# A change to a kernel

A Trainium2 kernel in raw Bass. Each change is traced through the code before it is run; then its result is given, and at the end why.

## The inputs

From the reference program:

~~~python
D_MODEL = 1024
BATCH = 1
SEQ = 256
DEPTH = 1
A_HEADS = 4
A_HEAD_DIM = 128
IDX_HEADS = 8
IDX_DIM = 64
TOPK_MAX = 256
B_HEADS = 4
B_KEY_DIM = 128
B_VAL_DIM = 128
B_CHUNK = 64
C_HEADS = 4
C_Q_RANK = 384
C_KV_RANK = 256
C_NOPE = 128
C_ROPE = 64
C_V = 128
ROPE_THETA = 10000.0
REL_BUCKETS = 32
REL_MAX_DIST = 128
D_FF = -(-8 * D_MODEL // (3 * 256)) * 256
QBLOCK = 128
EPS = 1e-6
N_BRANCH = 3
NEG_BIG = -1e30
LB_FLOOR = 1e-30
A_WIDTH = A_HEADS * A_HEAD_DIM
B_WIDTH = B_HEADS * B_VAL_DIM
C_WIDTH = C_HEADS * C_V
IN_SPLITS = (A_HEADS * A_HEAD_DIM, A_HEAD_DIM, A_HEAD_DIM,
             IDX_HEADS * IDX_DIM, IDX_DIM, IDX_HEADS,
             B_HEADS * B_KEY_DIM, B_HEADS * B_KEY_DIM,
             B_HEADS * B_VAL_DIM, B_HEADS * B_VAL_DIM,
             C_Q_RANK, C_KV_RANK, C_ROPE,
             N_BRANCH * D_MODEL)
IN_COLS = sum(IN_SPLITS)
PLE_DIM = 256
HEAD_DIM = 64
FOX_HEADS = 8
SB_HEADS = 8
FOX_WIDTH = FOX_HEADS * HEAD_DIM
D_FF_2 = 2816
def setup_inputs(seed=0):
    out = dict(first_inputs(seed))
    for name, value in second_inputs(seed + 1).items():
        if name != "x":
            out[name + "_2"] = value
    return out
def setup_inputs(seed=0):
    import zlib
    import numpy as np
    out = dict(_drawn_inputs(seed))
    spreads = {}
    factors = {'mla_q_norm': 8.0,
     'mla_kv_norm': 8.0,
     'hgrn_out_norm': 8.0,
     'attn_norm': 3.34,
     'ffn_norm': 5.05,
     'final_norm': 2.706,
     'ffn1_norm_2': 2.786,
     'forget_bias_2': 45.888,
     'q_norm_2': 8.0,
     'k_norm_2': 8.0,
     'ffn2_norm_2': 3.329,
     'ple_norm_2': 54.144}
    for name, (base, spread) in spreads.items():
        noise = np.random.default_rng([zlib.crc32(name.encode()), seed]).standard_normal(out[name].shape)
        drawn = base * np.exp(spread * noise) if base else spread * noise
        out[name] = __import__('jax').numpy.asarray(drawn.astype(out[name].dtype))
    for name, factor in factors.items():
        out[name] = (out[name] * factor).astype(out[name].dtype)
    return out
~~~

## The kernel

This version passes the check below. Parts that the changes do not touch are left out, as marked.

~~~python
from contextlib import ExitStack
import numpy as np
import concourse.bass as bass
from concourse import mybir
F32 = mybir.dt.float32
F32R = mybir.dt.float32r
I32 = mybir.dt.int32
ACT = mybir.ActivationFunctionType
ALU = mybir.AluOpType
AX = mybir.AxisListType
P = 128
T = 256
NT = T // P
D = 1024
KD = D // P
FF = 2816
KF = FF // P
A_H, B_H, C_H = 4, 4, 4
# ... lines 19 to 22 left out
FOX_H, HD = 8, 64
# ... lines 24 to 41 left out
for _n, _c in VEC_SIZES:
    VEC[_n] = _at
# ... lines 44 to 84 left out
def stream_plan():
# ... lines 86 to 88 left out
        tiles.extend((name, i, cols, half) for i in range(n))
    full = 2 * KD * P
    add("w_projT_a", 3, full, full // 2)
# ... lines 92 to 101 left out
    add("w_out1", 4, full, full // 2)
    add("w_gu0", KF, full, full // 2)
    add("w_dn0", 16, KF * P // 2, 6 * P)
    add("w_gu1", KF, full, full // 2)
    add("w_dn1", 16, KF * P // 2, 6 * P)
# ... lines 107 to 111 left out
    add("w_out2", 4, full, full // 2)
    add("w_gu2", KF, full, full // 2)
    add("w_dn2", 16, KF * P // 2, 6 * P)
    add("w_pg", 4, full, full // 2)
    add("w_pp", 1, full, full // 2)
    return tiles, first
TILES, FIRST = stream_plan()
BLOCKS, ENDS = {}, {}
def plan_blocks():
    n = 0
    g = FIRST
    plan = [("kpe_ik", 2, lambda i: 0), ("iq", 4, lambda i: 1 + i // 2), ("avw", 2, lambda i: 3),
            ("projT_b", 14, lambda i: 4 + i // 2), ("bq", 4, lambda i: g["w_projT_c"] + i // 2),
            ("bi", 2, lambda i: g["w_bi"] + 1), ("bg", 4, lambda i: g["w_projT_d"] + i // 2),
            ("gates1a", 8, lambda i: g["w_gates1a"] + i // 2),
            ("q_c", 6, lambda i: g["w_qb"] + i // 3), ("kv_c", 6, lambda i: g["w_kvb"]),
            ("gates1b", 16, lambda i: g["w_gates1b"] + i // 2), ("up1", 24, lambda i: g["w_up1"] + i // 4),
            ("out1", 8, lambda i: g["w_out1"] + i // 2),
            ("gu0", 44, lambda i: g["w_gu0"] + i // 2), ("dn0", 8, lambda i: g["w_dn0"] + 2 * i + 1),
            ("gu1", 44, lambda i: g["w_gu1"] + i // 2), ("dn1", 8, lambda i: g["w_dn1"] + 2 * i + 1),
            ("fvl", 4, lambda i: g["w_fvl"] + 1), ("qk2", 16, lambda i: g["w_qk2"] + i // 2),
            ("sv", 2, lambda i: g["w_sv"] + 1), ("gates2", 16, lambda i: g["w_gates2"] + i // 2),
            ("up2", 16, lambda i: g["w_up2"] + i // 4), ("out2", 8, lambda i: g["w_out2"] + i // 2),
            ("gu2", 44, lambda i: g["w_gu2"] + i // 2), ("dn2", 8, lambda i: g["w_dn2"] + 2 * i + 1),
            ("pgp", 16, lambda i: g["w_pg"] + i // 2 if i < 8 else g["w_pp"])]
    for name, count, end in plan:
        BLOCKS[name] = n
        for i in range(count):
            ENDS[n + i] = end(i)
        n += count
    return n
# ... lines 143 to 148 stand in the diff
        for _ in range(n):
            o.append(("tile", tile[0]))
            tile[0] += 1
    def steps(*names):
        o.extend(("step", s) for s in names)
    def phase(name, n):
        assert FIRST[name] == tile[0], (name, tile)
        o.append(("ffn" if "gu" in name or "dn" in name else "tiles", name))
        tile[0] += n
    steps("norm0", "distances")
    tiles(1); steps("bound0", "drel", "mask0")
    tiles(1); steps("idx00", "bound1", "bias0", "mask1")
    tiles(1); steps("idx01", "tables", "bias1", "mask2")
    tiles(1); steps("top_a0", "idx10", "bias2", "mask3")
    tiles(1); steps("top_b0", "idx11", "bias3", "mask4")
    tiles(1); steps("top_c0", "bias4", "mask5")
    tiles(1); steps("top_d0", "bias5")
    tiles(1); steps("top_a1")
    tiles(1); steps("input_squares", "top_b1")
    tiles(1); steps("mla_norm", "top_c1")
    tiles(1); steps("top_d1", "decay_a")
# ... lines 170 to 194 left out
    phase("w_gu0", KF); phase("w_dn0", 16)
    steps("norm2")
    phase("w_gu1", KF); phase("w_dn1", 16)
# ... lines 198 to 220 left out
    phase("w_gu2", KF); phase("w_dn2", 16)
    steps("norm6", "split_p")
    tiles(5)
    assert tile[0] == len(TILES), tile
# ... lines 225 to 238 left out
def build(nc, a, out_t):
    with ExitStack() as ctx:
        sems = {}
        def S(name):
            if name not in sems:
                sems[name] = ctx.enter_context(nc.semaphore(name))
            return sems[name]
# ... lines 246 to 258 left out
        tmp = fixed("tmp", (4, T))
# ... lines 260 to 291 left out
        av = arena("av", 9216, (NT, P))
# ... lines 293 to 303 left out
        bi = arena("bi", 19728, (NT, B_H * P))
# ... lines 305 to 347 left out
        hid = arena("hid", 0, (KF, 2 * T), F32R)
# ... lines 349 to 354 left out
        fv = arena("fv", 4096, (NT, FOX_H * HD))
        sv = arena("sv", 5120, (NT, FOX_H * HD))
# ... lines 357 to 373 left out
        s_pt0 = arena("s_pt0", 26944, (4, T))
        s_pt1 = arena("s_pt1", 27968, (4, P))
        s_keep1 = arena("s_keep1", 28480, (4 * (P + 1),))
        s_keep2 = s_keep
        n2sq = arena("n2sq", 17920, (8, T))
        n2r = arena("n2r", 19968, (8, T))
        praw = arena("praw", 16384, (2, T))
        ps = arena("ps", 16896, (2, 2 * T), F32R)
        pg = arena("pg", 0, (KD, T))
        pp = arena("pp", 2048, (2, T))
        acc = [ctx.enter_context(nc.psum_tensor(f"acc{i}", [P, 512], F32)) for i in range(4)]
        area_a = ctx.enter_context(nc.psum_tensor("area_a", [P, 4, T], F32))
        area_t = ctx.enter_context(nc.psum_tensor("area_t", [P, 4, T], F32))
        def keys(tt):
            return P * (tt + 1)
        def queries(tt):
            return slice(P * tt, P * tt + P)
        def cols(h):
            return slice(64 * (h % 2), 64 * (h % 2) + 64)
        HEAD_OF_SLOT = (0, 2, 1, 3)
        def heads4(v, n):
# ... lines 395 to 402 stand in the diff
            return VEC[{"norm0": "attn_norm", "norm1": "ffn_norm", "norm4": "mix_norm", "norm5": "ffn2_norm",
                        "norm6": "ple_norm"}[step]]
        def late_gain(step, k):
            c = 96 if step == "norm2" else norm_of(step)
            return (st if step == "norm2" else vec)[:, c + k:c + k + 1]
        SUMMED = {"norm1": "out1", "norm2": "dn0", "norm4": "dn1", "norm5": "out2", "norm6": "dn2"}
        SUMMED_NORMS = list(SUMMED)
        SQUARED = {BLOCKS[b] + k: (SUMMED_NORMS.index(n), k) for n, b in SUMMED.items() for k in range(KD)}
        VALUE_NORMS = ["norm0", "norm4"]
        RESIDUAL_OF = {s: (SUMMED[s], BLOCKS[SUMMED[s]]) for s in LATE_NORMS}
        LATE_BLOCK = {b + k: (s, k) for s, (_, b) in RESIDUAL_OF.items() for k in range(KD)}
        HS_BEFORE = {FIRST[n]: KD * i for i, n in enumerate(
            ("w_projT_a", "w_gu0", "w_gu1", "w_fvl", "w_gu2", "w_pg"))}
        MS_BEFORE = {FIRST[n]: KD * i for i, n in enumerate(("w_out1", "w_out2"))}
        ONE = {BLOCKS[b] + k for b, c in (("kpe_ik", 2), ("iq", 4), ("projT_b", 14), ("bq", 4), ("bg", 4),
                                         ("gates1a", 8), ("q_c", 6), ("kv_c", 4), ("gates1b", 16), ("up1", 24),
                                         ("out1", 8), ("qk2", 16), ("gates2", 16), ("up2", 16), ("out2", 8),
                                         ("pgp", 16)) for k in range(c)}
        ONE |= {BLOCKS[b] + k for b in ("dn0", "dn1", "dn2") for k in (3, 7)}
        GATED = {BLOCKS[b] + k: u + k for b, c, u in (("up1", 24, 0), ("up2", 16, 24)) for k in range(c)}
        block = ctx.enter_context(nc.Block())
        @block.sync
        def _(sp):
# ... lines 426 to 432 left out
            sp.dma_start(raw[:, 0, 0:TILES[0][2]], a["w_projT_a"][0]).then_inc(S("w_loaded0"), 16)
# ... lines 434 to 440 left out
            sp.dma_start(raw[:, 1, 0:TILES[1][2]], a["w_projT_a"][1]).then_inc(S("w_loaded1"), 16)
# ... lines 442 to 445 left out
            def load_run(name, count):
                g0 = FIRST[name]
                n = TILES[g0][2]
                with sp.Fori(0, count // 2) as i:
                    for j in range(2):
                        load(a[name][i * 2 + j], j, n, i * 4 + 2 * (g0 + j) - 2)
# ... lines 452 to 458 left out
            for g, (name, i, n, _) in enumerate(TILES):
                if name[2:4] in ("gu", "dn"):
                    if name not in done:
                        done.add(name)
                        load_run(name, KF if "gu" in name else 16)
                    if name == "w_gu0" and i == KF - 1:
                        sp.wait_ge(S("block_freed"), BLOCKS["gu0"] + 1)
                        sp.dma_start(fb[:], a["forget_bias"].partition_broadcast(P)).then_inc(S("fb_loaded"), 16)
                    if name == "w_gu2" and i == KF - 1:
# ... lines 468 to 479 left out
        def _(pe):
# ... lines 481 to 486 left out
            def block_t(slot, c0, n_k, n, h, k0=0, first=True, last=True, one=None):
                bank = acc[n % 4]
                for k in range(n_k):
                    c = c0 + k * P
                    if n in ONE if one is None else one:
# ... lines 492 to 504 left out
            def block_n(slot, c0, pitch, width, n_k, n, h, tt, k0=0, first=True, last=True):
                out = acc[n % 4][:, 0:width]
# ... lines 507 to 516 left out
            def first_tile(g, n):
# ... lines 518 to 520 left out
                src = (ms1 if TILES[g][0] == "w_out1" else ms2) if mixed else hs
                for k in range(KD):
# ... lines 523 to 526 left out
                    for b in range(2):
                        c = (b * KD + k) * P
                        if n in ONE:
                            m = one_region(acc[(n + b) % 4], whi[:, g % 2, c:c + P], wlo[:, g % 2, c:c + P],
                                           src[:, k, :], k == 0, k == KD - 1)
                        else:
                            mm(acc[(n + b) % 4][:, :], whi[:, g % 2, c:c + P], src[:, k, :], k == 0, False)
                            m = mm(acc[(n + b) % 4][:, 0:T], wlo[:, g % 2, c:c + P], src[:, k, 0:T], False,
                                   k == KD - 1)
                        if k == KD - 1:
                            m.then_inc(S("block_done"), 1)
# ... lines 538 to 559 left out
            def tile(g):
                name, i, _, _ = TILES[g]
                slot = g % 2
                first_of = {"w_projT_a": (BLOCKS["kpe_ik"], 2), "w_projT_b": (BLOCKS["projT_b"], 2),
                            "w_projT_c": (BLOCKS["bq"], 2), "w_projT_d": (BLOCKS["bg"], 2),
                            "w_gates1a": (BLOCKS["gates1a"], 2),
                            "w_gates1b": (BLOCKS["gates1b"], 2), "w_out1": (BLOCKS["out1"], 2),
                            "w_qk2": (BLOCKS["qk2"], 2), "w_gates2": (BLOCKS["gates2"], 2),
                            "w_out2": (BLOCKS["out2"], 2), "w_pg": (BLOCKS["pgp"], 2)}
                if (g in HS_BEFORE or g in MS_BEFORE) and name != "w_fvl":
                    first_tile(g, first_of[name][0])
                    if name == "w_pg":
                        square_sums("norm6")
                elif name in first_of:
                    n0, per = first_of[name]
                    for b in range(per):
# ... lines 576 to 578 left out
                        src = {"w_out1": ms1, "w_out2": ms2}.get(name, hs)
                        block_t(slot, b * KD * P, KD, n, src).then_inc(S("block_done"), 1)
                elif name in ("w_up1", "w_up2"):
# ... lines 582 to 584 left out
                    for b in range(4):
# ... lines 586 to 588 left out
                        block_t(slot, b * 4 * P, 4, n, src[i // 2]).then_inc(S("block_done"), 1)
                elif name == "w_avw":
                    n0 = BLOCKS["avw"]
                    bank_free(n0 + 1)
                    for half in range(2):
                        half_ready(g, half)
                        for tt in range(NT):
                            m = block_n(slot, half * 4 * AVW, AVW, AVW, 4, n0 + tt, hs, tt, 4 * half,
                                        half == 0, half == 1)
                            if half:
                                m.then_inc(S("block_done"), 1)
                elif name in ("w_bi", "w_sv"):
# ... lines 601 to 603 left out
                    for half in range(2):
                        half_ready(g, half)
                        for tt in range(NT):
                            m = block_n(slot, half * 1024, 512, 512, 2, n0 + tt, hs, tt, 4 * i + 2 * half,
                                        i == 0 and half == 0, i == 1 and half == 1)
                            if half and i:
                                m.then_inc(S("block_done"), 1)
                    if i == 0:
                        m.then_inc(S("part_done"), 1)
                elif name == "w_fvl":
# ... lines 614 to 616 left out
                    for half in range(2):
                        half_ready(g, half)
                        pe.wait_ge(S("hs_lo"), HS_BEFORE[FIRST[name]] + 4 * i + 2 * half + 2)
# ... lines 620 to 626 left out
                    else:
                        m.then_inc(S("block_done"), 4)
                elif name == "w_qb":
                    if i == 0:
                        pe.wait_ge(S("mla_split"), 1)
                    for b in range(3):
# ... lines 633 to 635 left out
                        block_t(slot, b * 3 * P, 3, n, cqs).then_inc(S("block_done"), 1)
                elif name == "w_kvb":
                    for b in range(4):
# ... lines 639 to 641 left out
                        block_t(slot, b * 2 * P, 2, n, ckvs).then_inc(S("block_done"), 1)
                    half_ready(g, 1)
                    for tt in range(NT):
                        n = BLOCKS["kv_c"] + 4 + tt
                        bank_free(n)
                        block_n(slot, 1024, 512, 512, 2, n, ckvs, tt).then_inc(S("block_done"), 1)
                elif name == "w_pp":
                    pe.wait_ge(S("p_split"), 2)
                    for b in range(KD):
                        n = BLOCKS["pgp"] + 8 + b
                        bank_free(n)
                        half_ready(g, b // 4)
                        block_t(slot, b * 2 * P, 2, n, ps).then_inc(S("block_done"), 1)
                else:
                    raise AssertionError(name)
            def gate_up(f):
                g0, n0 = FIRST[f"w_gu{f}"], BLOCKS[f"gu{f}"]
                first_tile(g0, n0)
                square_sums(("norm1", "norm2", "norm5")[f])
                for b in range(2):
                    bank_free(n0 + 2 + b)
                    half_ready(g0 + 1, b)
                    block_t((g0 + 1) % 2, b * KD * P, KD, n0 + 2 + b, hs).then_inc(S("block_done"), 1)
                with pe.Fori(1, KF // 2) as i:
                    for j in range(2):
                        for b in range(2):
                            pe.wait_ge(S("block_freed"), i * 4 + (n0 + 2 * j + b - 3))
                            pe.wait_ge(S("w_lo"), i * 4 + (2 * (g0 + j) + b + 1))
                            block_t((g0 + j) % 2, b * KD * P, KD, n0 + 2 * j + b, hs).then_inc(S("block_done"), 1)
            def down(f):
                g0, n0 = FIRST[f"w_dn{f}"], BLOCKS[f"dn{f}"]
                half = KF // 2
                with pe.Fori(0, 2) as i:
                    for o in range(4):
                        n, g = n0 + o, g0 + 2 * o
                        pe.wait_ge(S("block_freed"), i * 4 + (n - 3))
                        for part in range(2):
                            pe.wait_ge(S("hid_lo"), KF * f + half * (part + 1))
# ... lines 680 to 683 left out
                            m.then_inc(S("block_done" if part else "part_done"), 1)
            def have(*blocks):
                pe.wait_ge(S("block_freed"), max(blocks) + 1)
# ... lines 687 to 745 left out
            def step(name):
# ... lines 747 to 781 left out
                elif name == "dsa_o":
                    attend(name, d_pt0, d_pt1, lambda c, h: av[:, c, :], "dsa_t1", None)
# ... lines 784 to 821 left out
                elif name == "hgrn_o":
                    pe.wait_ge(S("hgrn_merged"), 9)
                    o = take(name)
                    for h in range(B_H):
                        for tt in range(NT):
                            v = slice(P * h, P * h + P)
                            m = mm(o[:, h, queries(tt)], bi[:, tt, v], h0[:, h, queries(tt)], True, tt == 0)
                            if tt:
                                m = mm(o[:, h, queries(1)], bi[:, 0, v], h1[:, h, :], False, True)
# ... lines 831 to 874 left out
                elif name.startswith(("fox_o", "sb_o")):
                    fox = name[0] == "f"
                    hg = int(name[-1])
                    v = fv if fox else sv
# ... lines 879 to 882 left out
            for kind, what in ORDER:
# ... lines 884 to 887 left out
                elif "gu" in what:
# ... lines 889 to 896 left out
        SUM_DEST = {}
        def dest(first, views):
            for k, v in enumerate(views):
                SUM_DEST[BLOCKS[first] + k if isinstance(first, str) else first + k] = v
# ... lines 901 to 912 left out
        dest("gates2", [gates2[:, k, :] for k in range(16)])
        dest("up2", [mixed2[:, k, :] if k < KD else up2[:, k % 4, :] for k in range(16)])
        dest("pgp", [pg[:, k, :] for k in range(8)] + [pp[:, k % 2, :] for k in range(8)])
        RESIDUAL = {BLOCKS[b] + k: (k, 1.0 if b in ("out1", "dn0") or b == "out2" else 0.5)
                    for b in ("out1", "dn0", "dn1", "out2", "dn2") for k in range(KD)}
        ENDING = {}
        for n_, g_ in ENDS.items():
            ENDING.setdefault(g_, []).append(n_)
        @block.scalar
        def _(act):
            def fn(out, in_, f, **kw):
                return nc.scalar.activation(out, in_, f, **kw)
            def link(ins):
                link.n += 1
                ins.then_inc(S("act_step"), 1)
                act.wait_ge(S("act_step"), link.n)
            link.n = 0
            flat = lambda v: v.rearrange("p a b -> p (a b)")
            def split_high(g, half):
                if g >= len(TILES):
                    return
# ... lines 934 to 942 stand in the diff
                i, k = SQUARED[n]
                act.wait_ge(S("block_freed"), n + 1)
                if k >= 2 or i:
                    act.wait_ge(S("squares_added"), (KD - 2) * i + (max(k - 2, 1) if k >= 2 else 0))
                if i and k < 2:
                    act.wait_ge(S("t_full"), TURN_T[SUMMED_NORMS[i - 1]] + 1)
                fn(sq_ring[:, k % 2, :], x[:, k, :], ACT.Square).then_inc(S("square"), 1)
                if SUMMED_NORMS[i] == "norm2":
                    if k >= 2:
                        act.wait_ge(S("squares2_added"), max(k - 2, 1))
                    g = VEC["final_norm"] + k
                    fn(sq_ring2[:, k % 2, :], x[:, k, :], ACT.Square, scale=vec[:, g:g + 1])\
                        .then_inc(S("square2"), 1)
            def residual_used(n):
                if n in LATE_BLOCK:
                    name, k = LATE_BLOCK[n]
                    act.wait_ge(S("block_freed"), n + 1)
                    fn(hs[:, k, 0:T], x[:, k, :], ACT.Copy, scale=late_gain(name, k)).then_inc(S("hs_hi"), 1)
                square(n)
            def mean_root(name):
                act.wait_ge(S("t_full"), TURN_T[name] + 1)
                if name == "norm2":
                    fn(xr1[:], area_t[:, 0, :], ACT.Sqrt, scale=1.0 / D, bias=epsb[:, 0:1])\
                        .then_inc(S("first_root"), 1)
                    act.wait_ge(S("means_joined"), 1)
# ... lines 968 to 996 stand in the diff
                        act.wait_ge(S(f"w_loaded{1 - j}"), (t - j) * 8 + (16 * ((g0 + j + 1) // 2) + 16))
                    fn(whi[:, 1 - j, c], raw[:, 1 - j, c], ACT.Copy).then_inc(S("w_hi"), 1)
                def copy_half(t, j, b):
                    k = (n0 + 2 * j + b) % 4
                    act.wait_ge(S("block_done"), t * 2 + (n0 + b + 1))
                    fn(tmp[:, k, :], acc[k][:, T:2 * T], ACT.Copy).then_inc(S("half_copied"), 1)
                def body(t, j, first=False, second=False, last=False):
                    if not first:
                        if second:
                            copy_half(0, 0, 1)
                            mean_root(("norm1", "norm2", "norm5")[f])
                            split_next(t, j, 0)
                            split_next(t, j, 1)
                        act.wait_ge(S("gate_scaled"), t + KF * f)
                        fn(sbuf[:, 1 - j, :], gbuf[:, 1 - j, :], ACT.Silu).then_inc(S("silu"), 1)
                        if not second:
                            copy_half(t - 1, 1 - j, 1)
                    if not last and not second:
                        split_next(t, j, 0)
                        split_next(t, j, 1)
                    if not first:
                        act.wait_ge(S("hid_value"), t + KF * f)
                        fn(hid[:, t - 1, 0:T], hbuf[:, 1 - j, :], ACT.Copy).then_inc(S("hid_hi"), 1)
                    if not last:
                        copy_half(t, j, 0)
                body(0, 0, first=True)
                body(1, 1, second=True)
# ... lines 1024 to 1029 stand in the diff
                    tile(g)
            def hs_high(value_sem, value_base, src):
                for k in range(KD):
                    act.wait_ge(S(value_sem), value_base + k + 1)
                    fn(hs[:, k, 0:T], src(k), ACT.Copy).then_inc(S("hs_hi"), 1)
            def mixed_high(i, chunks):
                for k in chunks:
                    act.wait_ge(S("mixed"), (16, 24 + 8)[i - 1] + k + 1)
                    fn((ms1, ms2)[i - 1][:, k, 0:T], (mixed1, mixed2)[i - 1][:, k, :], ACT.Copy)\
                        .then_inc(S("ms_hi"), 1)
            def norm(name):
                if name in LATE_NORMS:
                    residual_used(BLOCKS[SUMMED[name]] + KD - 1)
                    return
                if name == "norm4":
                    square(BLOCKS[SUMMED[name]] + KD - 1)
                else:
                    for k in range(KD):
                        if k % 4 == 0:
                            act.wait_ge(S(f"x_loaded{k // 4}"), 16)
                        fn(sq[:, k, :], x[:, k, :], ACT.Square).then_inc(S("direct_square"), 1)
                act.wait_ge(S("t_full"), TURN_T[name] + 1)
                fn(xr[:], area_t[:, 0, :], ACT.Sqrt, scale=1.0 / D, bias=epsb[:, 0:1]).then_inc(S("t_freed"), 1)
                hs_high("h_value", KD * VALUE_NORMS.index(name), lambda k: tmp[:, k % 4, :])
# ... lines 1054 to 1060 left out
            def turned(step, tag, tt, pt0, pt1):
                act.wait_ge(S("t_full"), TURN_T[step] + 1)
                t = flat(area_t)
                if tt:
                    fn(pt1[:, :, :], t[:, 512:1024].rearrange("p (h n) -> p h n", h=4), ACT.Copy)
                fn(pt0[:, :, queries(tt)], t[:, 0:512].rearrange("p (h n) -> p h n", h=4), ACT.Copy)\
                    .then_inc(S("t_freed"), 1)
            def out_high(step, dst):
                act.wait_ge(S("a_full"), TURN_A[step] + 1)
                n = dst.shape[1]
                fn(dst, area_a[:, 0:n, :], ACT.Copy).then_inc(S("mix_hi"), 1)
# ... lines 1072 to 1077 left out
            def step(name):
# ... lines 1079 to 1108 left out
                elif name == "mla_normed":
                    act.wait_ge(S("mla_value"), 1)
                    fn(cqs[:, :, 0:T], nval[:, 0:3, :], ACT.Copy)
                    fn(ckvs[:, :, 0:T], nval[:, 3:5, :], ACT.Copy).then_inc(S("mla_hi"), 1)
                elif name.startswith(("dsa_p", "mla_p", "fox_p")):
# ... lines 1114 to 1117 left out
                    for h in range(4):
                        m = fn(p[:, h, 0:keys(tt)], p[:, h, 0:keys(tt)], ACT.Copy, scale=rec[:, h:h + 1])
# ... lines 1120 to 1126 left out
                elif name in ("bias1", "bias5"):
                    act.wait_ge(S("t_full"), TURN_T[name] + 1)
                    out = stage[0 if name == "bias1" else 1]
                    fn(out[:], flat(area_t)[:, 0:out.shape[1]], ACT.Copy).then_inc(S("bias_staged"), 1)
# ... lines 1131 to 1156 left out
                elif name == "hgrn_n":
# ... lines 1158 to 1162 left out
                    fn(osplit[1][:, :, 0:T], hx[2][:].rearrange("p (h n) -> p h n", h=4), ACT.Copy)\
# ... lines 1164 to 1194 left out
                elif name == "forget":
                    act.wait_ge(S("t_full"), TURN_T[name] + 1)
                    fn(negf[0:FOX_H, :], area_t[0:FOX_H, 0, :], ACT.Copy, scale=-float(HD) ** 0.5)\
# ... lines 1198 to 1201 left out
                elif name.startswith("sb_s"):
                    hg, tt = int(name[-2]), int(name[-1])
                    n = 2 * hg + tt + 1
                    act.wait_ge(S("a_full"), TURN_A[name] + 1)
                    ks = keys(tt)
                    fn(s_z[:, :, 0:ks], area_a[:, :, 0:ks], ACT.Copy, scale=HD ** -0.5)
                    fn(s_a[:, :, 0:ks], area_a[:, :, 0:ks], ACT.Abs, scale=HD ** -0.5).then_inc(S("a_freed"), 1)
                    act.wait_ge(S("a_freed"), TURN_A[name] + 1)
                    link(fn(s_a[:, :, 0:ks], s_a[:, :, 0:ks], ACT.Exp, scale=-1.0))
                    fn(s_a[:, :, 0:ks], s_a[:, :, 0:ks], ACT.Ln, bias=1.0).then_inc(S("sb_log"), 1)
                elif name.startswith("sb_x"):
                    hg, tt = int(name[-2]), int(name[-1])
                    ks = keys(tt)
                    act.wait_ge(S("sb_arg"), 2 * hg + tt + 1)
                    fn(s_z[:, :, 0:ks], s_z[:, :, 0:ks], ACT.Exp).then_inc(S("sb_probs"), 1)
                elif name.startswith("fox_t"):
                    turned(name, "fox", int(name[-1]), f_pt0, f_pt1)
                elif name.startswith("sb_t"):
                    turned(name, "sb", int(name[-1]), s_pt0, s_pt1)
                elif name.startswith(("fox_o", "sb_o")):
                    hg = int(name[-1])
                    out_high(name, osplit2[0 if name[0] == "f" else 1][:, 2 * hg:2 * hg + 2, 0:T])
                elif name == "split_p":
# ... lines 1225 to 1232 stand in the diff
                elif kind == "step":
                    step(what)
                elif "gu" in what:
                    gate_up(int(what[-1]))
                else:
                    down(int(what[-1]))
        @block.vector
        def _(dve):
            v = nc.vector
            flat = lambda w: w.rearrange("p a b -> p (a b)")
            def link(ins):
                link.n += 1
                ins.then_inc(S("dve_step"), 1)
                dve.wait_ge(S("dve_step"), link.n)
            link.n = 0
            def split_low(g, half):
                if g >= len(TILES):
                    return
                _, _, n, mid = TILES[g]
                dve.wait_ge(S("w_hi"), 2 * g + half + 1)
                c = slice(0, mid) if half == 0 else slice(mid, n)
                v.tensor_tensor(wlo[:, g % 2, c], raw[:, g % 2, c], whi[:, g % 2, c].bitcast(F32), ALU.subtract)\
                    .then_inc(S("w_lo"), 1)
            halves = [0]
            def read_block(n):
                if n in ONE and n in SUM_DEST and n not in GATED and n < BLOCKS["pgp"]:
                    halves[0] += 1
                    dve.wait_ge(S("half_copied"), halves[0])
# ... lines 1261 to 1266 left out
                if n not in ONE and (n in SUM_DEST or n in RESIDUAL):
                    halves[0] += 1
                    dve.wait_ge(S("half_copied"), halves[0])
                    bank, t = acc[n % 4][:, 0:T], tmp[:, n % 4, :]
                else:
                    dve.wait_ge(S("block_done"), n + 1)
                    bank, t = acc[n % 4], None
                if n in RESIDUAL:
                    k, scale = RESIDUAL[n]
# ... lines 1276 to 1278 left out
                    else:
                        if t is None:
                            t = tmp[:, n % 4, :]
# ... lines 1282 to 1289 left out
                elif n in GATED:
                    u = GATED[n]
# ... lines 1292 to 1295 left out
                    v.tensor_tensor(SUM_DEST[n], bank[:, 0:T], g, ALU.mult).then_inc(S("block_freed"), 1)
                elif n in SUM_DEST and n < BLOCKS["pgp"] + 8:
                    v.tensor_tensor(SUM_DEST[n], bank[:, 0:T], xr[:], ALU.mult).then_inc(S("block_freed"), 1)
                elif n in SUM_DEST:
                    k = n - BLOCKS["pgp"] - 8
                    dve.wait_ge(S("ple_gate"), 1)
                    v.tensor_tensor(pp[:, k % 2, :], bank[:, 0:T], pg[:, k, :], ALU.mult)\
                        .then_inc(S("block_freed"), 1)
                    dve.wait_ge(S("block_freed"), n + 1)
                    v.tensor_tensor(x[:, k, :], x[:, k, :], pp[:, k % 2, :], ALU.add).then_inc(S("out_ready"), 1)
                elif n - BLOCKS["avw"] in (0, 1):
                    tt = n - BLOCKS["avw"]
                    v.tensor_copy(av[:, tt, :], bank[:, 0:P])
                    v.tensor_copy(iw[:, tt, :], bank[:, P:AVW]).then_inc(S("block_freed"), 1)
                elif n - BLOCKS["fvl"] in (2, 3):
                    dve.wait_ge(S("fb_loaded"), 16)
                    v.tensor_tensor(flog[:, n - BLOCKS["fvl"] - 2, :], bank[:, 0:FOX_H], fb[:], ALU.add)\
                        .then_inc(S("block_freed"), 1)
                else:
                    for name, buf, first in (("bi", bi, 0), ("kv_c", vc, 4), ("fvl", fv, 0), ("sv", sv, 0)):
                        if n - BLOCKS[name] - first in (0, 1):
                            v.tensor_copy(buf[:, n - BLOCKS[name] - first, :], bank[:, :])\
                                .then_inc(S("block_freed"), 1)
# ... lines 1319 to 1337 stand in the diff
                    v.tensor_tensor(wlo[:, 1 - j, c], raw[:, 1 - j, c], whi[:, 1 - j, c].bitcast(F32),
                                    ALU.subtract).then_inc(S("w_lo"), 1)
                def sum_halves(t, j, b):
                    k = (n0 + 2 * j + b) % 4
                    dve.wait_ge(S("half_copied"), t * 2 + (c0 + b + 1))
                    v.tensor_tensor((gbuf, ubuf)[b][:, j, :], acc[k][:, 0:T], tmp[:, k, :], ALU.add)\
                        .then_inc(S("block_freed"), 1)
                def scale_gate(t, j):
                    dve.wait_ge(S("block_freed"), t * 2 + (n0 + 1))
                    v.tensor_tensor(gbuf[:, j, :], gbuf[:, j, :], xr[:], ALU.mult).then_inc(S("gate_scaled"), 1)
                def body(t, j, first=False, second=False, last=False):
                    if not first:
                        sum_halves(t - 1, 1 - j, 1)
                        if second:
                            mean_factor(("norm1", "norm2", "norm5")[f])
                            scale_gate(0, 0)
                            split_next(t, j, 0)
                            split_next(t, j, 1)
                        dve.wait_ge(S("silu"), t + KF * f)
                        dve.wait_ge(S("block_freed"), t * 2 + n0)
                        v.tensor_tensor(hbuf[:, 1 - j, :], sbuf[:, 1 - j, :], ubuf[:, 1 - j, :], ALU.mult)\
                            .then_inc(S("hid_value"), 1)
                    if not last and not second:
                        split_next(t, j, 0)
                        split_next(t, j, 1)
                    if not first:
                        dve.wait_ge(S("hid_hi"), t + KF * f)
                        v.tensor_tensor(hid[:, t - 1, T:2 * T], hbuf[:, 1 - j, :], hid[:, t - 1, 0:T].bitcast(F32),
                                        ALU.subtract).then_inc(S("hid_lo"), 1)
                    if not last:
                        sum_halves(t, j, 0)
                        if not first:
                            scale_gate(t, j)
                body(0, 0, first=True)
                body(1, 1, second=True)
# ... lines 1373 to 1378 stand in the diff
                if f == 1:
                    link(v.reciprocal(xr1[:], xr1[:]))
                for g in range(FIRST[f"w_dn{f}"], FIRST[f"w_dn{f}"] + 16):
                    tile(g)
            HS_ORDER = ("norm0", "norm1", "norm2", "norm4", "norm5", "norm6")
            def hs_low(name, k, src):
                dve.wait_ge(S("hs_hi"), KD * HS_ORDER.index(name) + k + 1)
                v.tensor_tensor(hs[:, k, T:2 * T], src, hs[:, k, 0:T].bitcast(F32), ALU.subtract)\
                    .then_inc(S("hs_lo"), 1)
            def late_low(n):
                name, k = LATE_BLOCK[n]
                dve.wait_ge(S("hs_hi"), KD * HS_ORDER.index(name) + k + 1)
                v.scalar_tensor_tensor(hs[:, k, T:2 * T], x[:, k, :], late_gain(name, k),
                                       hs[:, k, 0:T].bitcast(F32), ALU.mult, ALU.subtract).then_inc(S("hs_lo"), 1)
            def mixed_low(i, chunks):
                m, ms = (mixed1, mixed2)[i - 1], (ms1, ms2)[i - 1]
                for k in chunks:
                    dve.wait_ge(S("ms_hi"), KD * (i - 1) + k + 1)
                    v.tensor_tensor(ms[:, k, T:2 * T], m[:, k, :], ms[:, k, 0:T].bitcast(F32), ALU.subtract)\
                        .then_inc(S("ms_lo"), 1)
            def mean_factor(name):
# ... lines 1400 to 1407 left out
            def norm(name):
# ... lines 1409 to 1413 left out
                for k in range(KD):
                    if k >= 2:
                        hs_low(name, k - 2, tmp[:, (k - 2) % 4, :])
                    v.scalar_tensor_tensor(tmp[:, k % 4, :], x[:, k, :], vec[:, g + k:g + k + 1], xr[:],
                                           ALU.mult, ALU.mult).then_inc(S("h_value"), 1)
                for k in (KD - 2, KD - 1):
                    hs_low(name, k, tmp[:, k % 4, :])
# ... lines 1421 to 1492 left out
            def exponents(lv):
# ... lines 1494 to 1496 left out
                if lv < 8:
# ... lines 1498 to 1501 left out
                    mid = bl[:, :, half - 1:half].to_broadcast([P, n, half])
                    v.tensor_tensor(el, mid, bl, ALU.subtract)
                    if half < CHUNK:
                        ins = v.tensor_tensor(er, br, mid, ALU.subtract)
# ... lines 1506 to 1733 left out
                    dve.wait_ge(S("decay_sum"), 1)
            def stick_breaking(name):
                hg, tt = int(name[-2]), int(name[-1])
                ks, n = keys(tt), 2 * hg + tt + 1
                keep = s_keep1 if tt == 0 else s_keep2
                width = 4 * (ks + 1)
                z, l = s_z[:, :, 0:ks], s_a[:, :, 0:ks]
                pad = s_pad[:, 0:width].rearrange("p (h n) -> p h n", h=4)
                after = s_after[:, 0:width].rearrange("p (h n) -> p h n", h=4)
                dve.wait_ge(S("sb_log"), n)
                link(v.scalar_tensor_tensor(l, z, 0.0, l, ALU.max, ALU.add))
                v.memset(pad[:, :, ks:ks + 1], 0.0)
                link(v.tensor_tensor(pad[:, :, 0:ks], l, heads4(causal(tt, C_S01), ks), ALU.mult))
                link(v.tensor_tensor_scan(s_after[:, width - 2::-1], keep[:, width - 1:0:-1],
                                          s_pad[:, width - 1:0:-1], 0.0, ALU.mult, ALU.add))
                v.tensor_tensor(z, z, heads4(causal(tt, C_SCM), ks), ALU.add)
                link(v.tensor_tensor(l, l, after[:, :, 0:ks], ALU.add))
                v.tensor_tensor(z, z, l, ALU.subtract).then_inc(S("sb_arg"), 1)
            v.memset(epsb[:], EPS).then_inc(S("eps_set"), 1)
            link(v.memset(ones_row[:], 1.0))
            dve.wait_ge(S("con_loaded"), 16)
# ... lines 1755 to 1762 stand in the diff
                elif kind == "step":
                    step(what)
                elif "gu" in what:
                    gate_up(int(what[-1]))
                else:
                    down(int(what[-1]))
        @block.gpsimd
        def _(pool):
            def gated_sums(up, mixed, block0, blocks, mixed_before):
                for u in range(blocks):
                    branch, k = u // KD, u % KD
                    pool.wait_ge(S("block_freed"), block0 + u + 1)
                    if branch == 0:
                        pool.sem_inc(S("mixed"), 1)
                        continue
                    pool.wait_ge(S("mixed"), mixed_before + u - KD + 1)
                    nc.gpsimd.tensor_tensor(mixed[:, k, :], mixed[:, k, :], up[:, u % 4, :], ALU.add)\
                        .then_inc(S("mixed"), 1)
            def sum_squares(i):
                if i:
                    pool.wait_ge(S("t_full"), TURN_T[SUMMED_NORMS[i - 1]] + 1)
# ... lines 1784 to 1815 left out
def kernel(**inputs):
    import concourse.bacc as bacc
    from concourse.bass_utils import run_bass_kernel_spmd
    i = {k: np.asarray(v) for k, v in inputs.items()}
    w = i["w_in"][0]
    sizes = (A_H * P, P, P, IDX_H * IDX_D, IDX_D, IDX_H, 512, 512, 512, 512, QR, KVR, ROPE, 3 * D)
    aq, ak, av, iq, ik, iw, bq, bf, bi, bg, cq, ckv, kpe, gl = np.split(w, np.cumsum(sizes)[:-1].tolist(), axis=1)
# ... lines 1823 to 1838 left out
    a["w_projT_a"] = grouped(tiled(proj, 6), 2)
    a["w_avw"] = chunked(cat(av, iw), KD)
    a["w_projT_b"] = grouped(tiled(cat(ak, aq, cq, ckv, bf), 14), 2)
    a["w_projT_c"] = grouped(tiled(bq, 4), 2)
    a["w_bi"] = chunked(bi, 4)
# ... lines 1844 to 1854 left out
    a["w_out1"] = grouped(tiled(i["w_out"][0], 8), 2)
    def gate_up(gate, up):
        return np.concatenate([tiled(gate, KF), tiled(up, KF)], axis=2)
    def down(m):
        t = tiled(m, KD)
        return np.ascontiguousarray(t.reshape(KD, P, 2, KF // 2 * P).transpose(0, 2, 1, 3).reshape(16, P, -1))
# ... lines 1861 to 1867 left out
    fq, fk, fv, fl, sq, sk, sv, gf, gs = np.split(w, np.cumsum(sizes)[:-1].tolist(), axis=1)
    a["w_qk2"] = grouped(tiled(cat(fq, fk, sq, sk), 16), 2)
    a["w_fvl"] = chunked(cat(fv, fl), 4)
    a["w_sv"] = chunked(sv, 4)
    a["w_gates2"] = grouped(tiled(cat(gf, gs), 16), 2)
    a["w_up2"] = np.concatenate([grouped(tiled(i[n][0], 8), 4) for n in ("w_branch_fox_2", "w_branch_sb_2")])
    a["w_out2"] = grouped(tiled(i["w_out_2"][0], 8), 2)
    a["w_pg"] = grouped(tiled(i["w_ple_gate_2"][0], 8), 2)
    a["w_pp"] = grouped(tiled(i["w_ple_proj_2"][0], 8), 8)
    for name, n, c, _ in TILES:
# ... lines 1878 to 1880 left out
    for name, arr in a.items():
# ... lines 1882 to 1889 left out
~~~

## The check

Each version is built for the chip and then run in the instruction-level simulator with its race detector on. The run must end, and the outputs must be finite and agree with the reference within bounds. A version can fail by a data race, a semaphore race, a deadlock, NaN or inf, wrong values, a read of memory that it has not written, or a refusal by the build. The simulator fills memory that was never written with NaN and refuses most reads of bytes that still belong to an earlier tile.

## Change 1, to the kernel above

~~~diff
--- before.py
+++ after.py
@@ -143,6 +143,13 @@
 N_BLOCKS = plan_blocks()
 DONE_AFTER = {g: max(n for n, e in ENDS.items() if e == g) + 1 for g in set(ENDS.values())}
 PARTS = [g for g in range(len(TILES)) if g not in DONE_AFTER]
+HALF_BLOCKS = {}
+for _n, _g in ENDS.items():
+    HALF_BLOCKS.setdefault(_g, []).append(_n)
+for _g, _ns in HALF_BLOCKS.items():
+    _whole = TILES[_g][0][2:4] in ("gu", "dn", "av", "bi", "sv", "fv")
+    HALF_BLOCKS[_g] = _ns if _whole else _ns[:{2: 1, 3: 2, 4: 2, 6: 4, 8: 4}[len(_ns)]]
+INTERLEAVED = [FIRST[_n] for _n in ("w_projT_a", "w_out1", "w_out2", "w_pg")]
 def order_of_work():
     o, tile = [], [0]
     def tiles(n):
@@ -395,8 +402,10 @@
             return v.unsqueeze(1).to_broadcast([P, 4, n])
         def causal(tt, c0):
             return con[:, c0 + (P if tt == 0 else 0):c0 + T]
-        def free_value(g):
+        def free_value(g, half):
             if g in DONE_AFTER:
+                if half == 0 and g not in INTERLEAVED:
+                    return "block_done", HALF_BLOCKS[g][-1] + 1
                 return "block_done", DONE_AFTER[g]
             return "part_done", PARTS.index(g) + 1
         def norm_of(step):
@@ -934,9 +943,9 @@
                 _, _, n, mid = TILES[g]
                 if half == 0:
                     act.wait_ge(S(f"w_loaded{g % 2}"), 16 * (g // 2 + 1))
-                    if g >= 2:
-                        s, v = free_value(g - 2)
-                        act.wait_ge(S(s), v)
+                if g >= 2:
+                    s, v = free_value(g - 2, half)
+                    act.wait_ge(S(s), v)
                 c = slice(0, mid) if half == 0 else slice(mid, n)
                 fn(whi[:, g % 2, c], raw[:, g % 2, c], ACT.Copy).then_inc(S("w_hi"), 1)
             def square(n):
@@ -968,29 +977,43 @@
                     fn(xr[:], xr[:], ACT.Sqrt, scale=1.0 / D).then_inc(S("t_freed"), 1)
                 else:
                     fn(xr[:], area_t[:, 0, :], ACT.Sqrt, scale=1.0 / D, bias=epsb[:, 0:1]).then_inc(S("t_freed"), 1)
+            made = [0]
+            def split_until(g, half):
+                while made[0] <= 2 * g + half:
+                    split_high(made[0] // 2, made[0] % 2)
+                    made[0] += 1
             def tile(g):
-                split_high(g + 1, 0)
-                split_high(g + 1, 1)
+                split_until(g + 1, 1)
                 if g == FIRST["w_pg"]:
                     mean_root("norm6")
                 blocks = ENDING.get(g, [])
-                for n in blocks:
-                    if n in SQUARED and SQUARED[n][1]:
-                        residual_used(n - 1)
-                    if n in ONE and n in SUM_DEST and n not in GATED and n < BLOCKS["pgp"]:
-                        act.wait_ge(S("block_done"), n + 1)
-                        fn(SUM_DEST[n], acc[n % 4][:, 0:T], ACT.Copy).then_inc(S("half_copied"), 1)
-                    elif n not in ONE and (n in SUM_DEST or n in RESIDUAL):
-                        act.wait_ge(S("block_done"), n + 1)
-                        fn(tmp[:, n % 4, :], acc[n % 4][:, T:2 * T], ACT.Copy).then_inc(S("half_copied"), 1)
+                if TILES[g][0][2:4] != "dn":
+                    for n in HALF_BLOCKS.get(g, []):
+                        take_block(n)
+                    split_until(g + 2, 0)
+                    for n in blocks[len(HALF_BLOCKS.get(g, [])):]:
+                        take_block(n)
+                    split_until(g + 2, 1)
+                else:
+                    for n in blocks:
+                        take_block(n)
                 if g == FIRST["w_pg"] + 3:
                     act.wait_ge(S("block_freed"), BLOCKS["pgp"] + 8)
                     fn(flat(pg[:, :, :]), flat(pg[:, :, :]), ACT.Sigmoid).then_inc(S("ple_gate"), 1)
+            def take_block(n):
+                if n in SQUARED and SQUARED[n][1]:
+                    residual_used(n - 1)
+                if n in ONE and n in SUM_DEST and n not in GATED and n < BLOCKS["pgp"]:
+                    act.wait_ge(S("block_done"), n + 1)
+                    fn(SUM_DEST[n], acc[n % 4][:, 0:T], ACT.Copy).then_inc(S("half_copied"), 1)
+                elif n not in ONE and (n in SUM_DEST or n in RESIDUAL):
+                    act.wait_ge(S("block_done"), n + 1)
+                    fn(tmp[:, n % 4, :], acc[n % 4][:, T:2 * T], ACT.Copy).then_inc(S("half_copied"), 1)
             def gate_up(f):
                 g0, n0 = FIRST[f"w_gu{f}"], BLOCKS[f"gu{f}"]
                 def split_next(t, j, half):
                     if isinstance(t, int):
-                        split_high(g0 + t + 1, half)
+                        split_until(g0 + t + 1, half)
                         return
                     c = slice(half * KD * P, (half + 1) * KD * P)
                     if half == 0:
@@ -1024,6 +1047,7 @@
                 with act.Fori(0, KF // 2 - 1) as i:
                     body(i * 2 + 2, 0)
                     body(i * 2 + 3, 1)
+                made[0] = 2 * (g0 + KF + 1)
                 body(KF, 0, last=True)
             def down(f):
                 for g in range(FIRST[f"w_dn{f}"], FIRST[f"w_dn{f}"] + 16):
@@ -1225,8 +1249,7 @@
                     act.wait_ge(S("p_loaded"), 16)
                     fn(ps[:, :, 0:T], praw[:, :, :], ACT.Copy).then_inc(S("p_hi"), 1)
             act.wait_ge(S("eps_set"), 1)
-            split_high(0, 0)
-            split_high(0, 1)
+            split_until(0, 1)
             for kind, what in ORDER:
                 if kind == "tile":
                     tile(what)
@@ -1319,19 +1342,32 @@
                             break
                     else:
                         raise AssertionError(n)
+            made = [0]
+            def split_until(g, half):
+                while made[0] <= 2 * g + half:
+                    split_low(made[0] // 2, made[0] % 2)
+                    made[0] += 1
             def tile(g):
-                split_low(g + 1, 0)
-                split_low(g + 1, 1)
+                split_until(g + 1, 1)
                 if g == FIRST["w_pg"]:
                     mean_factor("norm6")
-                for n in ENDING.get(g, []):
-                    read_block(n)
+                blocks = ENDING.get(g, [])
+                if TILES[g][0][2:4] != "dn":
+                    for n in HALF_BLOCKS.get(g, []):
+                        read_block(n)
+                    split_until(g + 2, 0)
+                    for n in blocks[len(HALF_BLOCKS.get(g, [])):]:
+                        read_block(n)
+                    split_until(g + 2, 1)
+                else:
+                    for n in blocks:
+                        read_block(n)
             def gate_up(f):
                 g0, n0 = FIRST[f"w_gu{f}"], BLOCKS[f"gu{f}"]
                 c0 = halves[0]
                 def split_next(t, j, half):
                     if isinstance(t, int):
-                        split_low(g0 + t + 1, half)
+                        split_until(g0 + t + 1, half)
                         return
                     c = slice(half * KD * P, (half + 1) * KD * P)
                     dve.wait_ge(S("w_hi"), t * 2 + (2 * g0 + half + 3))
@@ -1373,6 +1409,7 @@
                 with dve.Fori(0, KF // 2 - 1) as i:
                     body(i * 2 + 2, 0)
                     body(i * 2 + 3, 1)
+                made[0] = 2 * (g0 + KF + 1)
                 body(KF, 0, last=True)
                 halves[0] += 2 * KF
             def down(f):
@@ -1755,8 +1792,7 @@
             dve.wait_ge(S("vec_loaded"), 16)
             g1, g2 = VEC["final_norm"], VEC["ffn1_norm"]
             link(v.tensor_tensor(st[:, 96:96 + KD], vec[:, g1:g1 + KD], vec[:, g2:g2 + KD], ALU.mult))
-            split_low(0, 0)
-            split_low(0, 1)
+            split_until(0, 1)
             for kind, what in ORDER:
                 if kind == "tile":
                     tile(what)
~~~

### Trace

1. The hunks, in order.
   - Module level: `HALF_BLOCKS` maps a tile to the blocks that use its first column half; `INTERLEAVED` lists four first tiles.
   - `free_value(g, half)`: an earlier `block_done` threshold for half 0.
   - ACT `split_high`: both halves now wait for tile g-2, each on its own threshold.
   - ACT `tile`: a `made` cursor and `split_until`; the splits of tile g+2 move into tile g; the block code moves into `take_block`. Touches `whi`, `w_hi`, `half_copied`.
   - ACT `gate_up`: `split_next` goes through the cursor; `made[0]` is reset after the `Fori`.
   - ACT start: `split_until(0, 1)`.
   - DVE: the same for `split_low`, `wlo`, `w_lo`, `tile`, `gate_up` and the start.

2. Does the table build? Tiles with one ending block are the odd `dn` tiles (`g["w_dn0"] + 2 * i + 1`). Their `_whole` is true, so the conditional never looks up key 1. Other counts are 2 (kpe_ik, iq, projections, gates, out, avw, bi, sv, pg), 3 (q_c, `i // 3`), 4 (up, gu? no). For gu, `g["w_gu0"] + i // 2` gives 2, and it is whole; fvl's 4 is whole; up's is 4. kv_c gives 6 and w_pp gives 8. Every key exists. The loop assigns only to existing keys while iterating, which is legal. `"w_gates1a"[2:4]` is "ga", so it is not taken for "gu".

3. Does half 0 end where the listed blocks end?
   - Two blocks: `block_t(slot, b * KD * P, KD, ...)`, width 1024 columns, `mid = full // 2 = 1024`. Block 0 covers [0,1024), and the list is its first block.
   - up: `b * 4 * P`, so blocks 0 and 1 cover [0,1024); the list has two. `w_up1`'s `add` line is left out, but the block layout fits a half split.
   - w_kvb: `b * 2 * P`, four blocks cover [0,1024), then `half_ready(g, 1)` and columns from 1024. The list has four.
   - w_pp: `half_ready(g, b // 4)`, mid 1024, four blocks. Agrees.
   - w_qb: blocks of 384 columns, list length 1, correct if mid is at most 384. Its `add` line and its half waits are left out, so this remains open.

4. Interleaved tiles. `first_tile` runs k outside b, so block 0's matmuls alternate with block 1's. For `w_projT_a`, `w_out1`, `w_out2` and `w_pg`, `free_value` falls through to `DONE_AFTER[g]`. The other `first_tile` users are gu tiles, whose `HALF_BLOCKS` entry is whole. `w_fvl` and `w_bi` accumulate halves over all their blocks and are whole too. No tile whose blocks share a half early gets the early threshold.

5. Is an early overwrite of `whi` safe? Take tile 1 (iq, blocks 2 and 3), slot 1. ACT writes tile 3 half 0 into `whi[:, 1, 0:mid]` after `block_done >= 3`. `block_done` rises only on PE, for these blocks on each block's last matmul. The Trainium skill's TensorE page says matmuls start and complete in program order, so value 3 means block 2 has read `whi` and `wlo`. DVE also reads `whi` half 0 in `split_low(1, 0)`. PE consumed the resulting `wlo`, and the visible waits such as `half_ready(g, half)` show that consumption gated on `w_lo`, so that read precedes block 2's completion. DVE writes `wlo` only after `w_hi >= 2*3+0+1 = 7`, which follows ACT's wait. Half 1 waits for `DONE_AFTER[1] = 4`. Ordered.

6. Does `raw` hold the right tile? `load_run` gates tile g on `w_lo >= 2*g - 2`, both halves of tile g-2. In tile 0, ACT now reaches `split_high(2, 0)` before the following steps and waits `w_loaded0 >= 32`. That load needs tile 0 fully split, done at start by `split_until(0, 1)` on both engines. The wait is made at half 0 only, but half 1 is later on the same queue, and the slot is not reloaded before its `w_lo`. The general load code for plain tiles is partly left out, so an extra wait in it cannot be checked.

7. Cycle between ACT, DVE and PE? Take an out1 tile g with blocks n, n+1.
   - ACT: `take_block(n)` (needs `block_freed >= n`), split(g+2,0) (needs `block_done >= n+1`, or n+2 when interleaved), `take_block(n+1)` (needs `block_freed >= n+1`), split(g+2,1).
   - DVE: `read_block(n)`, wait for `w_hi`, `read_block(n+1)`, wait for `w_hi`.
   - PE needs `block_freed` n-3 and n-2 for its banks, from earlier blocks.
   
   ACT's first split waits on PE alone and the load; DVE then proceeds. With the interleaved tile, PE finishes both blocks without needing block n freed, because they sit in different banks of four. No cycle.

8. Steps now follow the two-ahead split. The new requirement is that PE completes tile g before ACT runs the steps after g. In `order_of_work` the three engines walk one list, and PE's tile g precedes those steps on PE as well. For blocks that ACT copies it already waited on `block_done`. For part tiles such as w_bi 0, the wait is `part_done`, raised when PE passes the tile. w_qb needs `mla_split`, and ACT already waited on those q_c blocks in the same tile if they are summed. For w_pp, DVE waits `ple_gate`, sent at the end of ACT's tile pg+3. There g+2 equals `len(TILES)`, so the splits return at once.

9. Cursor across the feed-forward phases. The last out1 tile is g0-1, non-dn, so it makes g0+1 in full; `made` is 2*(g0+2). `body(0,0)` then splits nothing. `body(1,1)` makes g0+2. The `Fori` runs 10 trips, t = 2..21, splitting g0+3..g0+22. `made[0] = 2*(g0+23)` marks g0+KF done. The first dn tile, g0+22, then makes g0+23. After dn, only g+1 is made, so gu1 enters with g0 made and `body(0,0)` makes g0+1. ACT and DVE carry identical cursors, and `w_hi`/`w_lo` values keep tile order.

10. Counting `half_copied`: `take_block` runs in the old block order, and DVE reads in the same order, so `halves[0]` stays aligned. `tmp[:, n % 4, :]` is written only after `block_done` n, whose bank wait means block n-4 was read. Waits moved earlier on ACT and DVE, so there the instructions after both splits of a tile keep every order they had.

11. Were half 1's old free waits lost? Old half 1 followed half 0's whole-tile wait. The new one waits itself: `s, v = free_value(g - 2, half)` sits outside `if half == 0`. For w_gu's dynamic form the old code remains.

12. Weighing. The riskiest new access is ACT's write of half 0 of `whi` while PE still runs the second half of the same slot. It closes by `"block_done", HALF_BLOCKS[g][-1] + 1` with the `INTERLEAVED` exception. The unseen mid of w_qb and the unseen load waits leave a small risk of a data race or a deadlock. The printed lines point to a pass.

Verdict before the run: it passes the check (chance of passing: 86 in 100).

### Result

The version failed with a data race.

~~~text
RaceCondition: Single-core race (core 0)
WRITE(whi_52) without proper synchronization with prior op READ(whi_52) which is PE instruction #1103, but this WRITE is only synchronized with PE instructions through #1101.
Prior Instruction I-1783 :  PE Matmult out=[dt.float32@acc2_set:[[512, 128], [1, 256]]] in=[dt.float32r@cqs_75_set+256:[[1536, 128], [1, 256]], dt.float32r@whi_52_set+2848:[[4160, 128], [1, 128]]] start_tensor_calc=False stop_tensor_calc=False tile_size=(128, 128) tile_position=(0, 0) 
Current Instruction I-6555 : ACT Activation wait:S[block_done]>=42 out=[dt.float32r@whi_52_set+2080:[[4160, 128], [1, 1024]]] in=[dt.float32@raw_51_set+2080:[[4160, 128], [1, 1024]], 0, 1, 0] func=ActivationFunctionType.Copy  update:S[w_hi]++1
~~~

## Trying a fix

The message sets PE's read of `whi`, at offset 2848, against ACT's write from 2080, 1024 columns wide, after `block_done` 42. The plan numbers `q_c` from 40, so the first `w_qb` tile holds blocks 40 to 42. `2: 1, 3: 2` keeps two of three, blocks 40 and 41; step 3 misread that length as one. Block 42 starts at column 2 * 384 = 768, which is 2848 - 2080, and its bank is `acc2`. The write is the incoming `w_kvb` tile's half 0, sized by its own `mid`, so it can overwrite columns 768 to 1023 before block 42 reads them. The second `w_qb` tile repeats the slip with threshold 45. The repair must await all three blocks. The table cures both tiles and keeps the early release elsewhere; the other printed layouts end at 1024.

~~~diff
--- before.py
+++ after.py
@@ -149,5 +149,5 @@
 for _g, _ns in HALF_BLOCKS.items():
     _whole = TILES[_g][0][2:4] in ("gu", "dn", "av", "bi", "sv", "fv")
-    HALF_BLOCKS[_g] = _ns if _whole else _ns[:{2: 1, 3: 2, 4: 2, 6: 4, 8: 4}[len(_ns)]]
+    HALF_BLOCKS[_g] = _ns if _whole else _ns[:{2: 1, 3: 3, 4: 2, 6: 4, 8: 4}[len(_ns)]]
 INTERLEAVED = [FIRST[_n] for _n in ("w_projT_a", "w_out1", "w_out2", "w_pg")]
 def order_of_work():
~~~

The thresholds become 43 and 46, so PE has finished every `w_qb` block before half 0 of the next tile lands. ACT and DVE both take all three blocks first and then split twice, in matching order, so no count moves. The extra wait needs only PE and banks freed by earlier reads, which adds no cycle. What remains is a later fault that the first one hid, for instance at left-out load waits or in a tile whose layout is not printed. Chance of passing: 88 in 100.

The patched version passed the check.

The run confirms that awaiting the third block suffices; no chip ran it. The patch cures the fault and gives up only the early release in the `w_qb` tiles. No run reported the race of the second `w_qb` tile, and which tile follows it in its slot rests on left-out plan lines. "needs only PE and banks freed" is false: a third block also needs its split weights, and the first `w_qb` tile waits for `mla_split`, though blocks 40 and 41 needed that signal already.

## Why change 1 failed

A partial release is valid only if the next write to the slot covers no column that the outgoing tile's unfinished blocks still have to read. `HALF_BLOCKS` describes the outgoing tile, while `split_high` takes its width from the incoming one. The rule comes from the code and the message. The Trainium skill says engines synchronize only through semaphores, so a chip could also overwrite weights before PE reads them. Before the change, half 0 waited for the whole tile.

The trace in hindsight. Step 3 failed. It wrote that w_qb has "list length 1, correct if mid is at most 384", and it compared the list with w_qb's own mid, while the bytes overwritten are the first half of tile g+2. The printed lines gave enough for doubt: `("q_c", 6, lambda i: g["w_qb"] + i // 3)` gives two tiles, `kv_c` follows in the plan, and step 3 itself had w_kvb's four blocks fill 1024 columns.

Step 5 tested only tile 1 into tile 3, and generalised from that. Tile 3 is `w_avw`, whose first half is four chunks of `AVW` (128 + 8) columns, 544 in all, so it fits inside the 1024 columns that block 2 releases. Step 12 therefore took `HALF_BLOCKS[g][-1] + 1` as closing the access, and left the risk to unseen lines. The patched version changes only the table entry that step 3 misread. The counts in steps 6 and 9 hold up.

To carry over. When a buffer slot is released in parts, check the columns that the outgoing tile's unfinished blocks still read against the columns of the part that the next tile writes there, for every pair of tile layouts that follow each other in that slot, not only for one pair that happens to fit.
